# A change to a kernel

A Trainium2 kernel in raw Bass. Each change is traced through the code before it is run; then its result is given, and at the end why.

## The inputs

From the reference program:

~~~python
D_MODEL = 1024
BATCH = 1
SEQ = 256
DEPTH = 2
CHUNK = 64
N_MIXERS = 2
N_ATTN_LAYERS = (DEPTH + 1) // 2
N_REC_LAYERS = DEPTH // 2
N_HEADS = 16
HEAD_DIM = D_MODEL // N_HEADS
LEFT_CHUNKS = 8
BAND_CHUNKS = LEFT_CHUNKS + 1
BAND = BAND_CHUNKS * CHUNK
MAX_REL_DIST = 128
N_REL = 2 * MAX_REL_DIST + 1
NEG_INF = -1e30
D_RNN = D_MODEL
N_RG_BLOCKS = 8
RG_BLOCK = D_RNN // N_RG_BLOCKS
CONV_WIDTH = 4
RG_C = 8.0
D_FF = 4 * D_MODEL
RMS_EPS = 1e-6
DEPTH_2 = 1
HEAD_DIM_2 = 64
ATTN_WIDTH = D_MODEL // 2
N_ATTN_HEADS = ATTN_WIDTH // HEAD_DIM_2
N_KV_HEADS = 2
KV_WIDTH = N_KV_HEADS * HEAD_DIM_2
WINDOW = 128
BLOCK = 128
ROPE_THETA = 500000.0
ROTARY_DIM = HEAD_DIM_2 // 4
POOL_WINDOWS = (2, 4, 8, 16)
N_POOL_GROUPS = len(POOL_WINDOWS)
POOL_WIDTH = D_MODEL // 2
POOL_GROUP_WIDTH = POOL_WIDTH // N_POOL_GROUPS
MIX_WIDTH = ATTN_WIDTH + POOL_WIDTH
IN_WIDTH = ATTN_WIDTH + 2 * KV_WIDTH + POOL_WIDTH
D_FF_2 = 2816
EPS = 1e-6
_drawn_inputs = setup_inputs
def setup_inputs(seed=0):
    out = dict(first_inputs(seed))
    for name, value in second_inputs(seed + 1).items():
        if name != "x":
            out[name + "_2"] = value
    return out
def setup_inputs(seed=0):
    import zlib
    import numpy as np
    out = dict(_drawn_inputs(seed))
    spreads = {}
    factors = {'rec_b_ga': 28.226,
     'rec_b_gx': 8.0,
     'rec_b_o': 4.418,
     'sink_logits_2': 30.501,
     'ffn2_norm_2': 3.067}
    for name, (base, spread) in spreads.items():
        noise = np.random.default_rng([zlib.crc32(name.encode()), seed]).standard_normal(out[name].shape)
        drawn = base * np.exp(spread * noise) if base else spread * noise
        out[name] = jnp.asarray(drawn.astype(out[name].dtype))
    for name, factor in factors.items():
        out[name] = (out[name] * factor).astype(out[name].dtype)
    return out
~~~

## The kernel

This version passes the check below. Parts that the changes do not touch are left out, as marked.

~~~python
from contextlib import ExitStack, contextmanager
import numpy as np
import concourse.bass as bass
from concourse import mybir
F32 = mybir.dt.float32
F32R = mybir.dt.float32r
BF16 = mybir.dt.bfloat16
ACT = mybir.ActivationFunctionType
ALU = mybir.AluOpType
P = 128
S = 256
T = S // P
D = 1024
KB = D // P
EPS = 1e-6
HD = 64
QSCALE = HD ** -0.5
N_HEADS, CHUNK, MAX_REL = 16, 64, 128
CONV = 4
D_FF, D_FF_2 = 4096, 2816
HEADS_2, KV_2, WINDOW, ROT, THETA = 8, 2, 128, 16, 500000.0
POOL_WINDOWS = (2, 4, 8, 16)
PG = len(POOL_WINDOWS)
NEG = -1e30
PIECE = 2048
RING = 3
RAW = 6
LOOK = RING - 1
BODY = 6
VECTORS = [("norm_mix0", 8), ("norm_mlp0", 8), ("norm_mix1", 8), ("norm_mlp1", 8), ("norm_final", 8),
# ... lines 31 to 33 left out
    def __init__(self, count):
        self.count, self.reg = count, None
class Step:
    def __init__(self, c, loop=None, per=0):
        self.c, self.loop, self.per = c, loop, per
    def of(self, mult=1, plus=0):
        return Step(self.c * mult + plus, self.loop, self.per * mult)
    def value(self):
        return self.c if self.loop is None else self.loop.reg * self.per + self.c
    def slot(self, n):
        assert self.loop is None or self.per % n == 0
        return self.c % n
def as_step(x):
    return x if isinstance(x, Step) else Step(x)
class Series:
    def __init__(self, nc, name, unit=1):
        self.sem, self.unit, self.claimed = nc.alloc_semaphore(name), unit, 0
    def claim(self, n):
        self.claimed += n
        return self.claimed - n
class Plan:
    def __init__(self, nc, engines):
        self.queues = {e: [] for e in engines}
        self.done = {e: Series(nc, f"{e}_done") for e in engines}
        self.named, self.loop_now = {}, None
    def op(self, engine, emit, after=(), name=None, signal=None):
        if name:
            assert signal is None and self.loop_now is None and name not in self.named, name
            signal = self.done[engine]
            self.named[name] = (signal, Step(signal.claim(1)))
        self.queues[engine].append((emit, list(after), signal))
    @contextmanager
    def loop(self, count):
        self.loop_now = loop = Loop(count)
        outer, self.queues = self.queues, {e: [] for e in self.queues}
        yield loop
        for e, body in self.queues.items():
            if body:
                outer[e].append((loop, body, None))
        self.queues, self.loop_now = outer, None
    def write(self, engine, e):
        self._write(e, self.queues[engine], {})
    def _write(self, e, entries, met):
        for emit, after, signal in entries:
# ... lines 78 to 97 left out
def steps(plan, first, count, per, body, straight=0):
    turns = (count - straight) // per
    if turns > 1:
        with plan.loop(turns) as loop:
            for k in range(per):
                body(Step(first + k, loop, per))
    else:
        turns = 0
    for k in range(first + turns * per, first + count):
        body(Step(k))
def bcast(ap, *dims):
    return bass.AP(tensor=ap.tensor, offset=ap.offset, ap=[list(ap.ap[0])] + [list(d) for d in dims])
def build(nc, A, out):
    plan = Plan(nc, ("sp", "act", "dve", "pool", "pe"))
    op = plan.op
    def sb(name, shape, dt=F32):
        return nc.alloc_sbuf_tensor(name, shape, dt)[tuple(slice(None) for _ in shape)]
# ... lines 115 to 134 left out
    work = nc.alloc_sbuf_tensor("work", [P, work_bytes // 4], F32)
    bank = [nc.alloc_psum_tensor(f"bank{i}", [P, 512], F32)[:, :] for i in range(8)]
    acc = [[bank[0], bank[1]], [bank[2], bank[3]]]
    RMS_BANK = bank[7]
    def at(kib, *shape):
        n, o = int(np.prod(shape)), int(kib * 256)
        assert (o + n) * 4 <= work_bytes, (kib, shape)
        v = work[:, o:o + n]
        if len(shape) == 1:
            return v
        names = "abcd"[:len(shape)]
        return v.rearrange(f"p ({' '.join(names)}) -> p {' '.join(names)}", **dict(zip(names, shape)))
    def r32(ap):
        return ap.bitcast(F32)
# ... lines 149 to 151 left out
    def col(name, k):
        return cols[:, col_at[name] + k:col_at[name] + k + 1]
    def gain(name):
        return cols[:, col_at[name]:col_at[name] + KB]
    landed = [Series(nc, f"landed{i}", 16) for i in range(RAW)]
# ... lines 157 to 164 left out
    acc_done = Series(nc, "acc_done")
    turned = Series(nc, "turned")
# ... lines 167 to 172 left out
    def load(name, dst, src, engine="pool", after=()):
        const_in[name] = Series(nc, f"in_{name}", 16)
        op(engine, lambda e: e.dma_start(dst, src), after=after, signal=const_in[name])
    def has(name):
        return (const_in[name], 0)
    class Stream:
        n = 0
    def u_src(w, cstep):
        v = w.rearrange("(k p) c -> p k c", p=P)
        return lambda: v[:, :, bass.ds(cstep.value(), 2 * P)]
    def d_src(w, rstep):
        return lambda: w[bass.ds(rstep.value(), 2 * P), :].rearrange("(k p) c -> p k c", p=P)
    def load_piece(n, src, kind):
        n, slot = as_step(n), as_step(n).slot(RAW)
        dst = raw[slot].rearrange("p (k c) -> p k c", k=KB if kind == "U" else 2)
        op("sp", lambda e: e.dma_start(dst, src()), after=[(lo_done, n.of(1, -RAW))] if free(n, RAW) else [],
           signal=landed[slot])
    def free(n, ring):
        return n.loop is not None or n.c >= ring
    def split_hi(n):
        n = as_step(n)
        s, r = n.slot(RING), n.slot(RAW)
        after = [(landed[r], Step(n.c // RAW, n.loop, n.per // RAW))]
        if free(n, RING):
            after.append((used, n.of(1, -RING)))
        op("act", lambda e: e.activation(w_hi[s], raw[r], ACT.Copy), after=after, signal=hi_done)
    def split_lo(n):
        n = as_step(n)
        s, r = n.slot(RING), n.slot(RAW)
        op("dve", lambda e: e.tensor_tensor(w_lo[s], raw[r], r32(w_hi[s]), ALU.subtract),
           after=[(hi_done, n)], signal=lo_done)
    def split_piece(n):
        if as_step(n).loop is not None or as_step(n).c < TOTAL:
            split_hi(n), split_lo(n)
    def split_now(n):
        return [(hi_done, n), (lo_done, n)]
    def u_piece(n, dst, after=(), after_k=None, between=None, freed=None):
# ... lines 210 to 212 left out
        def block(k):
            def emit(e):
                for b in range(2):
                    o = dst[:, b * S:(b + 1) * S]
                    for i, (w, x) in enumerate(((whi, xT_hi), (whi, xT_lo), (wlo, xT_hi))):
                        last = e.matmul(o, w[:, k, b * P:(b + 1) * P], x[:, k, :],
                                        start=(k == 0 and b == 0 and i == 0), stop=(k == KB - 1 and i == 2),
                                        skip_group_check=True)
                return last
            return emit
        for k in range(KB):
            op("pe", block(k), after=(list(after) + split_now(n) if k == 0 else []) + (after_k(k) if after_k else []),
               signal=used if k == KB - 1 else None, name=f"{freed}{k}" if freed and k < KB - 1 else None)
            if after_k and turn_later:
# ... lines 227 to 233 left out
        def emit(e):
            for kk in kks:
                xhi, xlo = lhs(kk, t)
                for x, ws in ((xhi, (whi, wlo)), (xlo, (whi,))):
                    for w in ws:
                        for half in halves:
                            mm = e.matmul(acc[t][half], x, w[:, kk, half * 512:(half + 1) * 512],
                                          start=(first and kk == 0 and x is xhi and w is whi),
                                          stop=(last and kk == 1 and x is xlo), skip_group_check=True)
            return mm
        op("pe", emit, after=after, signal=signal)
    def d_piece(n, lhs, first=False, after=()):
        n = as_step(n)
        for t in range(T):
            d_part(n, lhs, t, (0, 1), (0, 1), first, after=list(after) + split_now(n) if t == 0 else (),
                   signal=used if t == T - 1 else None)
    def last_d_pieces(one, two):
        (n1, lhs1, after1), (n2, lhs2, after2) = one, two
        c = acc_done.claim(2)
        d_part(n1, lhs1, 0, (0, 1), (0, 1), after=list(after1) + split_now(n1))
        d_part(n2, lhs2, 0, (0, 1), (0, 1), last=True, after=list(after2) + split_now(n2), signal=acc_done)
        closing.extend([
            lambda: d_part(n1, lhs1, 1, (0,), (0, 1)),
            lambda: d_part(n1, lhs1, 1, (1,), (0, 1), signal=used),
            lambda: d_part(n2, lhs2, 1, (0, 1), (0,), last=True, signal=acc_done),
            lambda: d_part(n2, lhs2, 1, (0,), (1,)),
            lambda: d_part(n2, lhs2, 1, (1,), (1,), last=True, signal=used)])
        return [[(acc_done, c)] * 2, [(acc_done, c + 1), (used, n2)]]
    closing, split_later = [], []
    def close(n=5):
        for part in closing[:n]:
            part()
        del closing[:n]
    vec_rows = at(0, 2, P)
    VEC_ROWS = [P, ncols - P]
    vec_in = [Series(nc, f"vec_in{g}", 16) for g in range(2)]
    for g, n in enumerate(VEC_ROWS):
        op("act", lambda e, g=g, n=n: e.dma_start(vec_rows[0:n, g, :], A["vectors"][g * P:g * P + n, :]),
           signal=vec_in[g])
    x_in = [Series(nc, f"x_in{t}", 16) for t in range(T)]
    for t in range(T):
        op("sp", lambda e, t=t: e.dma_start(h[:, t, :], A["x"][t * P:(t + 1) * P, :]), signal=x_in[t])
    op("pool", lambda e: e.memset(ident, 0.0), name="ident0")
    op("pool", lambda e: e.affine_select(out=ident, in_=ident, compare_op=ALU.not_equal, fill=1.0, base=0,
                                         pattern=[[-1, P]], channel_multiplier=1), after=["ident0"], name="ident")
    op("pool", lambda e: e.memset(ones, 1.0), name="ones")
    op("pool", lambda e: e.memset(minus_half, -0.5), name="minus_half")
    op("pool", lambda e: e.memset(zeros, 0.0), name="zeros")
    op("act", lambda e: e.activation(tiny[:, 0, 0:1], ones[:, 0:1], ACT.Copy), after=["ones"])
    def turn_vectors(g):
        rows = VEC_ROWS[g]
        return lambda e: e.transpose(bank[0][:, g * P:g * P + rows], vec_rows[0:rows, g, :], ident[0:rows, 0:rows])
    for g in range(2):
        op("pe", turn_vectors(g), after=["ident", (vec_in[g], 0)], name=f"vec_turn{g}")
    op("dve", lambda e: e.tensor_copy(cols, bank[0][:, 0:ncols]), after=["vec_turn1"], name="cols")
    norms, turn_later, QS = [], [], 4
    def turn_h(name, gains, acc0=None, scale=1.0, between=None, x_at=4,
               turn_banks=(5, 6, 7, 0)):
        j = len(norms)
        norms.append(name)
        base = turned.claim(QS * T)
        assert x_full.claim(QS * T) == xhi_done.claim(QS * T) == base == QS * T * j
        assert xlo_done[0].claim(QS) == xlo_done[1].claim(QS) == QS * j
        full = at(x_at, QS, 2 * P)
        banks = [bank[i] for i in turn_banks]
        def add(t, q):
            if acc0 is not None:
                op("dve", lambda e: e.scalar_tensor_tensor(
                    out=h[:, t, q * 2 * P:(q + 1) * 2 * P], in0=acc[t][q // 2][:, (q % 2) * 2 * P:(q % 2 + 1) * 2 * P],
                    scalar=scale, in1=h[:, t, q * 2 * P:(q + 1) * 2 * P], op0=ALU.mult, op1=ALU.add),
                    after=[acc0[t][q // 2]], name=f"{name}_h{t}{q}")
        def turn(t, q):
            def emit(e):
                for i in range(2):
                    k = 2 * q + i
                    tr = e.transpose(banks[q][:, i * P:(i + 1) * P], h[:, t, k * P:(k + 1) * P], ident)
                return tr
            have = [f"{name}_h{t}{q}"] if acc0 is not None else [(x_in[t], 0)]
            op("pe", emit, after=have + ["ident"] + ([(x_full, base + q)] if t else []), signal=turned)
        def gained(t, q):
            op("dve", lambda e: e.tensor_tensor(
                full[:, q, :].rearrange("p (k s) -> p k s", k=2),
                banks[q][:, 0:2 * P].rearrange("p (k s) -> p k s", k=2),
                bcast(gains[:, q * 2:q * 2 + 2], [1, 2], [0, P]), ALU.mult),
                after=[(turned, base + QS * t + q), "cols"] + ([(xlo_done[0], QS * j + q)] if t else []),
                signal=x_full)
        def halves(t, q):
            i = base + QS * t + q
            src = full[:, q, :].rearrange("p (k s) -> p k s", k=2)
            hi, lo = (x[:, q * 2:q * 2 + 2, t * P:(t + 1) * P] for x in (xT_hi, xT_lo))
            op("act", lambda e: e.activation(hi, src, ACT.Copy), after=[(x_full, i)], signal=xhi_done)
            op("dve" if t else "pool", lambda e: e.tensor_tensor(lo, src, r32(hi), ALU.subtract),
               after=[(xhi_done, i)], signal=xlo_done[t])
        junk = at(0, D)
        def square(t):
            have = [f"{name}_h{t}3"] if acc0 is not None else [(x_in[t], 0)]
            op("act", lambda e, t=t: e.activation(junk, h[:, t, :], ACT.Square, accum_out=ssq[:, t:t + 1]),
               after=have + ([f"{name}_ss0"] if t else ["cols"]), name=f"{name}_ss{t}")
        for t in range(T):
            add(t, 0)
            for q in range(QS + 1):
                if q + 1 < QS:
                    add(t, q + 1)
                if q < QS:
                    gained(t, q)
                if q:
# ... lines 340 to 346 left out
        square(0), square(1)
        if acc0 is None:
            for t in range(T):
                for q in range(QS):
                    turn(t, q)
        else:
# ... lines 353 to 359 left out
            turn(1, 1)
            turn_later.extend([lambda q=q: turn(1, q) for q in range(2, QS)])
        for t in range(T):
            make_rstd(f"{name}_r{t}", t, f"{name}_ss{t}")
            last = f"{name}_r{t}"
            if between is not None:
                op("dve", lambda e, t=t: e.scalar_tensor_tensor(
                    out=h[:, t, :], in0=h[:, t, :], scalar=rstd[:, t:t + 1], in1=between, op0=ALU.mult,
                    op1=ALU.mult),
                   after=[last, f"{name}_ss{t}", (turned, base + QS * t + QS - 1), has("norm_final")],
                   name=f"{name}_n{t}")
                op("act", lambda e, t=t: e.activation(junk, h[:, t, :], ACT.Square,
# ... lines 372 to 380 left out
    def make_rstd(name, i, ss):
        v = rstd[:, i:i + 1]
        op("pool", lambda e: e.tensor_scalar(v, ssq[:, i:i + 1], 1.0 / D, EPS, ALU.mult, ALU.add), after=[ss],
           name=f"{name}_v")
        op("pool", lambda e: e.tensor_tensor(v, v, minus_half, ALU.pow), after=[f"{name}_v", "minus_half"],
           name=name)
    def spread_rms(name):
        for t in range(T):
            op("pe", lambda e, t=t: e.matmul(RMS_BANK[:, t * P:(t + 1) * P], ones[:, 0:P], diag[:, t, :],
                                             start=True, stop=True),
               after=[f"{name}_diag{t}", "ones", (xlo_done[1], QS * len(norms) - 1)], name=f"{name}_spread{t}")
        op("dve", lambda e: e.tensor_copy(rms, RMS_BANK[:, 0:S]), after=[f"{name}_spread{T - 1}"],
           name=f"{name}_rms")
    def x_block_ready(j):
        return lambda k: [(xlo_done[t], QS * (j - 1) + k // 2) for t in range(T)]
    def rms_pair():
        return bcast(rms, [0, 2], [1, S])
    def pair(ap):
        return ap.rearrange("p (b s) -> p b s", b=2)
    def feed_forward(name, ups, down, width, straight=0):
        pairs, nu = width // (2 * P), len(ups)
        each, n0, bufs = nu + 1, Stream.n, (3 if nu == 1 else 2)
        b_zt, b_zf = z_t.claim(pairs), z_f.claim(pairs)
        b_zg = z_g.claim(pairs) if nu == 2 else 0
        b_hi, b_lo = zhi_done.claim(pairs), zlo_done.claim(pairs)
        j = len(norms)
        tmp = [at(0, 2 * S), at(2, 2 * S), at(4, 2 * S)]
        def ups_at(p):
            return Step(n0) if p.loop is None and p.c == 0 else p.of(each, n0 - 1)
        def d_at(p):
            return p.of(each, n0 + each - 1) if p.loop is None and p.c == pairs - 1 \
                else p.of(each, n0 + 2 * each - 2)
        def psum_of(p, i):
            return bank[4 + p.slot(bufs) * nu + i]
        def up(p):
            n = ups_at(p)
            for i, w in enumerate(ups):
                load_piece(n.of(1, i), u_src(w, p.of(2 * P)), "U")
            for i in range(nu):
                after = []
                if free(p, bufs):
                    after = [(z_t, p.of(1, b_zt - bufs))]
                first = p.loop is None and p.c == 0 and i == 0
                u_piece(n.of(1, i), psum_of(p, i), after=after, after_k=x_block_ready(j) if first else None)
        def down_of(p):
            n = d_at(p)
            load_piece(n, d_src(down, p.of(2 * P)), "D")
            s = p.slot(bufs)
            return n, lambda kk, t: (z_hi[:, s, kk * S + t * P:kk * S + (t + 1) * P],
                                     z_lo[:, s, kk * S + t * P:kk * S + (t + 1) * P]), \
                [(zhi_done, p.of(1, b_hi)), (zlo_done, p.of(1, b_lo))]
# ... lines 432 to 465 left out
        def turn(p):
            up(p)
            n, lhs, after = down_of(p.of(1, -1))
            d_piece(n, lhs, after=after)
            n = ups_at(p)
            for i in range(each - 1):
                split_piece(n.of(1, i + LOOK))
            finish_z(p)
            split_piece(n.of(1, each - 1 + LOOK))
# ... lines 475 to 487 left out
    def project(name, w, order, ready):
        n0, pieces = Stream.n, []
        for m, i in enumerate(order):
            load_piece(n0 + m, d_src(w, Step(i * 2 * P)), "D")
            pieces.append((Step(n0 + m), lambda kk, t, i=i: (xT_hi[:, 2 * i + kk, t * P:(t + 1) * P],
                                                             xT_lo[:, 2 * i + kk, t * P:(t + 1) * P]), ready(i)))
            if m < len(order) - 2:
                d_piece(*pieces[m][:2], first=(m == 0), after=pieces[m][2])
            if m < len(order) - 1:
                split_piece(n0 + m + LOOK)
        split_later.append(n0 + len(order) - 1 + LOOK)
        Stream.n += len(order)
        return last_d_pieces(*pieces[-2:])
    def attention(name, pairs, widths, masks, qT, kT, v, o, pt, pp, ready, sinks=False, stage_mask=None):
        A_ = {k: Series(nc, f"{name}_{k}") for k in
# ... lines 503 to 508 left out
        def prev(series, j, n=1, plus=0):
            return [(series, j.of(n, plus))] if j.loop is not None or j.c * n + plus >= 0 else []
        def split_qk(j):
            for i, (x, xh, xl) in enumerate(((qT, q_hi, q_lo), (kT, k_hi, k_lo))):
                op("act", lambda e, x=x, xh=xh: e.activation(xh, x[:, bass.ds(j.value(), 1), :].squeeze(1)
                                                             if j.loop else x[:, j.c, :], ACT.Copy),
                   after=prev(A_["s"], j, 2, -1) + ready, signal=A_["qkhi"])
                op("dve", lambda e, x=x, xh=xh, xl=xl: e.tensor_tensor(
                    xl, x[:, bass.ds(j.value(), 1), :].squeeze(1) if j.loop else x[:, j.c, :], r32(xh),
                    ALU.subtract), after=[(A_["qkhi"], j.of(2, i))], signal=A_["qklo"])
        def scores(j):
            for hd in range(2):
                r = slice(hd * HD, (hd + 1) * HD)
                def emit(e, r=r, hd=hd):
                    for t in range(T):
                        dst = bank[4 + hd][:, off[t]:off[t] + widths[t]]
                        for i, (q_, k_) in enumerate(((q_hi, k_hi), (q_hi, k_lo), (q_lo, k_hi))):
                            mm = e.matmul(dst, q_[r, t * P:(t + 1) * P], k_[r, 0:widths[t]], start=(i == 0),
                                          stop=(i == 2))
                    return mm
                op("pe", emit, after=[(A_["qklo"], j.of(2, 1))] + prev(A_["tm"], j, 4, 2 * hd - 3),
                   signal=A_["s"])
# ... lines 531 to 544 left out
                def sink_of(e):
                    s_ = sink[:, bass.ds(j.of(2, hd).value(), 1)] if j.loop else sink[:, j.c * 2 + hd:j.c * 2 + hd + 1]
                    return s_
# ... lines 548 to 555 left out
        def exps(j, hd):
            for t in range(T):
                sl = slice(off[t], off[t] + widths[t])
                c = 2 * hd + t
                op("act", lambda e, sl=sl, c=c: e.activation(pp[hd][:, sl], pp[hd][:, sl], ACT.Exp,
                                                             bias=nm[:, c:c + 1], accum_out=sm[:, c:c + 1]),
                   after=[(A_["nm"], j.of(2, hd))], signal=A_["ex"] if t == T - 1 else None)
            if sinks and hd == 1:
                op("act", lambda e: e.activation(es, sd, ACT.Exp), after=[(A_["sd"], j.of(4, 3))],
                   signal=A_["es"])
        def turn_weights(j):
            for hd in range(2):
                def emit(e, hd=hd):
                    for i, (t, kt) in enumerate(tiles):
                        a = off[t] + kt * P
                        tr = e.transpose(bank[6 + hd][:, i * P:(i + 1) * P], pp[hd][:, a:a + P], ident)
                    return tr
                op("pe", emit, after=[(A_["ex"], j.of(2, hd))] + prev(A_[f"pt{hd}"], j, 1, -1),
                   signal=A_["tr"])
        def copy_turned(j, hd):
            n = len(tiles) * P
            after = [(A_["tr"], j.of(2, hd))] + prev(A_["pv"], j, 1, -1)
            if hd:
                op("act", lambda e: e.activation(pt[hd][:, 0:n], bank[6 + hd][:, 0:n], ACT.Copy), after=after,
                   signal=A_["pt1"])
            else:
                op("dve", lambda e: e.tensor_copy(pt[hd][:, 0:n], bank[6 + hd][:, 0:n]), after=after,
                   signal=A_["pt0"])
        def apply_weights(j):
            def emit(e):
                for hd in range(2):
                    for t in range(T):
                        mine = [(i, kt) for i, (tt, kt) in enumerate(tiles) if tt == t]
                        for m, (i, kt) in enumerate(mine):
                            src = v[:, kt, bass.ds(j.of(P).value(), P)] if j.loop else \
                                v[:, kt, j.c * P:(j.c + 1) * P]
                            mm = e.matmul(bank[0][:, (2 * hd + t) * P:(2 * hd + t + 1) * P],
                                          pt[hd][:, i * P:(i + 1) * P], src, start=(m == 0),
                                          stop=(m == len(mine) - 1))
                return mm
            op("pe", emit, after=[(A_["pt0"], j), (A_["pt1"], j)] + prev(A_["o"], j, 1, -1) + ready,
               signal=A_["pv"])
        def recips(j):
            done = [(A_["ex"], j.of(2, 1))]
            if sinks:
                op("dve", lambda e: e.tensor_tensor(sm, sm, es, ALU.add), after=done + [(A_["es"], j)],
                   signal=A_["sa"])
                done = [(A_["sa"], j)]
            op("dve", lambda e: e.reciprocal(rc, sm), after=done + prev(A_["o"], j, 1, -1), signal=A_["rc"])
        def store_o(j):
            def emit(e):
                dst = o[:, bass.ds(j.value(), 1), :, :].squeeze(1) if j.loop else o[:, j.c, :, :]
                return e.tensor_tensor(dst.rearrange("p t (h d) -> p h t d", h=2),
                                       bass.AP(tensor=bank[0].tensor, offset=bank[0].offset,
                                               ap=[list(bank[0].ap[0]), [2 * P + HD, 2], [P, 2], [1, HD]]),
                                       bcast(rc, [2, 2], [1, 2], [0, HD]), ALU.mult)
            op("dve", emit, after=[(A_["pv"], j), (A_["rc"], j), (A_["qklo"], j.of(2, 1))], signal=A_["o"])
# ... lines 613 to 615 left out
        def side(j):
            if stage_mask:
                op("pool", lambda e: stage_mask(e, j), after=prev(A_["tm"], j, 4, -1) + ready, signal=A_["msk"])
            if sinks:
                op("pool", lambda e: e.tensor_copy(sink_pair, sink[:, bass.ds(j.of(2).value(), 2)] if j.loop
                                                   else sink[:, 2 * j.c:2 * j.c + 2]),
                   after=prev(A_["sd"], j, 4, -1) + [has("sink")], signal=A_["sx"])
        def turn(j, more):
            side(j)
            scores(j)
            before = j.of(1, -1)
            have_before = j.loop is not None or j.c > 0
            if have_before:
                recips(before)
                turn_weights(before)
            if more:
                split_qk_act(j.of(1, 1))
            if have_before:
                copy_turned(before, 1)
            mask_and_max(j, 0)
            exps(j, 0)
            if have_before:
                copy_turned(before, 0)
            mask_and_max(j, 1)
            exps(j, 1)
            if more:
                split_qk_dve(j.of(1, 1))
            if have_before:
                apply_weights(before)
                store_o(before)
        def split_qk_act(j):
            q = plan.queues["dve"]
            k = len(q)
            split_qk(j)
            held.extend(q[k:])
            del q[k:]
        def split_qk_dve(j):
            plan.queues["dve"].extend(held)
            held.clear()
# ... lines 655 to 670 left out
            def emit(e, m=m, dst=dst):
                for i in range(4):
                    tr = e.transpose(dst[:, i * P:(i + 1) * P], o[:, 2 * m + i // 2, i % 2, :], ident)
                return tr
# ... lines 675 to 684 left out
    TOTAL = 4 + 8 + 4 + 2 * (D_FF // 256) + 8 + 4 + 2 * (D_FF // 256) + 3 * (D_FF_2 // 256) + 5 + 4 \
        + 3 * (D_FF_2 // 256)
    for n in range(LOOK):
        split_piece(n)
    turn_h("L0", gain("norm_mix0"), x_at=40, turn_banks=(5, 6, 7, 4))
    ER, FAR = 384, 2 * MAX_REL
    table, er = at(2, FAR + 1), at(4, ER)
    load("rel", table[0:N_HEADS, :], A["rel"], engine="pool")
    op("dve", lambda e: e.tensor_copy(er[0:N_HEADS, 0:FAR], table[0:N_HEADS, 1:FAR + 1]), after=[has("rel")],
       name="er_near")
    op("dve", lambda e: e.tensor_copy(er[0:N_HEADS, FAR:ER], bcast(table[0:N_HEADS, FAR:FAR + 1], [0, ER - FAR])),
       name="er_far")
    er_dram = nc.dram_tensor("er_scratch", [N_HEADS, ER], F32, kind="Internal").ap()
# ... lines 698 to 700 left out
    load("bias", falling, bass.AP(tensor=er_dram.tensor, offset=0, ap=[[1, P], [ER, N_HEADS], [1, S]]), engine="pool",
         after=[(er_out, 0)])
    op("pool", lambda e: e.tensor_copy(bias, falling[:, :, ::-1]), after=[has("bias")], name="bias_rising")
    op("pool", lambda e: e.memset(bias[0:CHUNK, :, S - CHUNK:], NEG), after=["bias_rising"], name="bias")
    load("gate_a", gate_w[:, 0], A["w_ga"].rearrange("n c e -> c n e"), engine="pool")
# ... lines 706 to 714 left out
    def small(fn, extra_after=()):
        prior = [chain[-1]] if chain else ["cols"]
        chain.append(f"sp{len(chain)}")
        op("dve", fn, after=prior + list(extra_after), name=chain[-1])
    small(lambda e: e.tensor_scalar(sp[0], a_, -1.0, None, ALU.mult))
    small(lambda e: e.tensor_tensor(sp[1], a_, sp[0], ALU.min))
    op("act", lambda e: e.activation(sp[2], sp[1], ACT.Exp), after=[chain[-1]], name="sp_exp")
    small(lambda e: e.tensor_scalar(sp[3], sp[2], 2.0, None, ALU.add), ["sp_exp"])
    small(lambda e: e.reciprocal(sp[4], sp[3]))
    small(lambda e: e.tensor_tensor(sp[3], sp[2], sp[4], ALU.mult))
    small(lambda e: e.tensor_tensor(sp[4], sp[3], sp[3], ALU.mult))
    TERMS = 9
    small(lambda e: e.tensor_scalar(sp[5], sp[4], 1.0 / (2 * TERMS + 1), 1.0 / (2 * TERMS - 1), ALU.mult, ALU.add))
    for m in range(TERMS - 2, -1, -1):
        small(lambda e: e.tensor_tensor(sp[5], sp[5], sp[4], ALU.mult))
        small(lambda e, m=m: e.tensor_scalar(sp[5], sp[5], 1.0 / (2 * m + 1), None, ALU.add))
    small(lambda e: e.tensor_tensor(sp[5], sp[5], sp[3], ALU.mult))
    small(lambda e: e.tensor_scalar(sp[0], sp[0], 0.0, None, ALU.max))
    small(lambda e: e.scalar_tensor_tensor(out=sp[5], in0=sp[5], scalar=2.0, in1=sp[0], op0=ALU.mult, op1=ALU.add))
    small(lambda e: e.tensor_scalar(spp, sp[5], 8.0, None, ALU.mult))
    small(lambda e: e.tensor_scalar(spn, sp[5], -8.0, None, ALU.mult))
    small(lambda e: e.tensor_tensor(gg, cols[:, col_at["norm_final"]:col_at["norm_final"] + KB],
                                    cols[:, col_at["ffn1_norm"]:col_at["ffn1_norm"] + KB], ALU.mult))
    def vec(name, i=0):
        return cols[:, col_at[name] + i * KB:col_at[name] + (i + 1) * KB]
    small(lambda e: e.tensor_tensor(conv_bias, vec("conv_w"), vec("conv_w", 1), ALU.add))
    for tap in range(2, CONV):
        small(lambda e, tap=tap: e.tensor_tensor(conv_bias, conv_bias, vec("conv_w", tap), ALU.add))
    small(lambda e: e.tensor_tensor(conv_bias, conv_bias, vec("b_in"), ALU.mult))
    small(lambda e: e.tensor_tensor(conv_bias, conv_bias, vec("conv_b"), ALU.add))
    w_qkv = A["w_qkv"]
    qT, kT, v = at(24, KB, S), at(32, KB, S), None
    j0 = len(norms)
    acc0 = project("v", w_qkv[:, 2 * D:3 * D], range(4),
                   lambda i: [(xlo_done[t], QS * (j0 - 1) + i) for t in range(T)])
    close()
    v = vbuf = sb("v", [P, T, D])
    for t in range(T):
        for half in range(2):
            op("act", lambda e, t=t, half=half: e.activation(v[:, t, half * 512:(half + 1) * 512], acc[t][half],
                                                             ACT.Copy, scale=rstd[:, t:t + 1]),
               after=[acc0[t][half], f"L0_r{t}"], name=f"v{t}{half}")
    split_piece(split_later.pop())
    spread_rms("L0")
# ... lines 759 to 764 left out
        to = (qT if p < 4 else kT)[:, 2 * (p % 4):2 * (p % 4) + 2, :]
        op("dve", lambda e, to=to, dst=dst, p=p: e.scalar_tensor_tensor(
            out=to, in0=pair(dst), scalar=QSCALE if p < 4 else 1.0, in1=rms_pair(), op0=ALU.mult, op1=ALU.mult),
           after=[(used, n0 + p), "L0_rms"] + ([chain[-1], "bias_rising"] if p == 0 else []), signal=z_t)
    Stream.n += 8
    stage = sb("stage", [P, 2, S])
    def stage_bias(e, j):
        src = bias[:, bass.ds(j.of(2).value(), 2), :] if j.loop else bias[:, 2 * j.c:2 * j.c + 2, :]
        return e.tensor_copy(stage, src)
    pp = [at(0, 384), at(1.5, 384)]
    pt = [at(3, 384), at(4.5, 384)]
    mb = attention("a1", KB, [P, S], lambda hd, t: stage[:, hd, S - [P, S][t]:], qT, kT, v,
                   o=qT.rearrange("p j (t c) -> p j t c", t=T), pt=pt, pp=pp,
                   ready=[(z_t, b_zt + 7), "v11", "bias", "L0_ss1"],
                   stage_mask=stage_bias)
    a0 = project("wo", A["w_o"], range(4), lambda i: [(mix_lo, mb + i)])
    turn_h("M0", gain("norm_mlp0"), a0)
    a0 = feed_forward("M0", [A["w1"][0]], A["w2"][0], D_FF)
    turn_h("L1", gain("norm_mix1"), a0)
    BP = S + CONV - 1
    xb, xc, rr, nt = at(4, KB, BP), at(13, KB, S), at(21, KB, S), at(29, KB, S)
    ig, sq = [at(37 + i, S) for i in range(2)], [at(39 + i, S) for i in range(2)]
    bo = at(41, D)
    load("b_o", bo, bass.AP(tensor=A["b_o"].tensor, offset=A["b_o"].offset, ap=[[0, P], [1, D]]), after=["L1_h13"])
    for t in range(T):
        op("pool", lambda e, t=t: e.tensor_tensor(h[:, t, :], h[:, t, :], bo, ALU.add),
           after=[has("b_o"), (turned, QS * T * len(norms) - 1), f"L1_ss{t}"], name=f"h_bo{t}")
    op("dve", lambda e: e.tensor_scalar(xb[:, :, 0:CONV - 1],
                                        bcast(cols[:, col_at["b_in"]:col_at["b_in"] + 1], [1, KB], [0, CONV - 1]),
                                        -1.0, None, ALU.mult),
       after=["L1_ss1", (xlo_done[1], QS * len(norms) - 1)], name="conv_pad")
    w_in = A["w_in"]
    n0, b_zt, j1 = Stream.n, z_t.claim(8), len(norms)
    def x_pair(p):
        op("dve", lambda e: e.tensor_tensor(xb[:, 2 * p:2 * p + 2, CONV - 1:], pair(bank[4 + p % 3]), rms_pair(),
                                            ALU.mult), after=[(used, n0 + p), "L1_rms", "L1_ss1"], signal=z_t)
    def conv(p):
        for n in (2 * p, 2 * p + 1):
            op("pool", lambda e, n=n: e.tensor_scalar(xc[:, n, :], xb[:, n, 0:S], col("conv_w", n),
                                                      conv_bias[:, n:n + 1], ALU.mult, ALU.add),
               after=[(z_t, b_zt + p), "conv_pad"], name=f"conv{n}_0")
        for n in (2 * p, 2 * p + 1):
            for tap in range(1, CONV):
                op("dve", lambda e, n=n, tap=tap: e.scalar_tensor_tensor(
                    out=xc[:, n, :], in0=xb[:, n, tap:tap + S], scalar=col("conv_w", tap * KB + n), in1=xc[:, n, :],
                    op0=ALU.mult, op1=ALU.add), after=[f"conv{n}_{tap - 1}"], name=f"conv{n}_{tap}")
    def gates(n):
        dst = bank[n % 4]
        def emit(e):
            e.matmul(dst[:, 0:S], gate_w[:, 0, n, :], xc[:, n, :], start=True, stop=True)
            return e.matmul(dst[:, S:2 * S], gate_w[:, 1, n, :], xc[:, n, :], start=True, stop=True)
        op("pe", emit, after=[f"conv{n}_{CONV - 1}", has("gate_a"), has("gate_x")] +
           ([f"ig{n - 4}"] if n >= 4 else []), name=f"gates{n}")
        op("act", lambda e: e.activation(rr[:, n, :], dst[:, 0:S], ACT.Sigmoid, bias=col("b_ga", n)),
           after=[f"gates{n}", chain[-1]], name=f"r{n}")
        op("act", lambda e: e.activation(ig[n % 2], dst[:, S:2 * S], ACT.Sigmoid, bias=col("b_gx", n)),
           after=[f"bx{n - 2}"] if n >= 2 else [], name=f"ig{n}")
        op("act", lambda e: e.activation(nt[:, n, :], rr[:, n, :], ACT.Tanh, scale=spp[:, n:n + 1]),
           after=[f"r{n}"], name=f"nt{n}")
        op("pool", lambda e: e.tensor_tensor(xc[:, n, :], xc[:, n, :], ig[n % 2], ALU.mult), after=[f"ig{n}"],
           name=f"bx{n}")
    def decays():
        for n in range(KB):
            op("act", lambda e, n=n: e.activation(rr[:, n, :], rr[:, n, :], ACT.Exp, scale=spn[:, n:n + 1]),
               after=[f"nt{n}"], name=f"a{n}")
            op("pool", lambda e, n=n: e.tensor_tensor(sq[n % 2], rr[:, n, :], rr[:, n, :], ALU.mult),
               after=[f"a{n}"] + ([f"m{n - 2}"] if n >= 2 else []), name=f"sq{n}")
            op("dve", lambda e, n=n: e.scalar_tensor_tensor(out=nt[:, n, :], in0=sq[n % 2], scalar=1.0,
                                                            in1=nt[:, n, :], op0=ALU.add, op1=ALU.mult),
               after=[f"sq{n}"], name=f"m{n}")
    def scans():
        for n in range(KB):
            op("act", lambda e, n=n: e.activation(nt[:, n, :], nt[:, n, :], ACT.Sqrt), after=[f"m{n}"],
               name=f"mult{n}")
            op("dve" if n < KB // 2 else "pool", lambda e, n=n: e.tensor_tensor(xc[:, n, :], xc[:, n, :],
                                                                                nt[:, n, :], ALU.mult),
               after=[f"mult{n}", f"bx{n}"], name=f"b{n}")
            op("dve", lambda e, n=n: e.tensor_tensor_scan(nt[:, n, :], rr[:, n, :], xc[:, n, :], 0.0, ALU.mult,
                                                          ALU.add), after=[f"b{n}"], name=f"hs{n}")
    def y_pair(p):
        op("dve", lambda e: e.tensor_tensor(xb[:, 2 * p:2 * p + 2, 0:S], pair(bank[[5, 6, 7, 4][p]]), rms_pair(),
                                            ALU.mult),
           after=[(used, n0 + 4 + p)] + [f"conv{n}_{CONV - 1}" for n in range(2 * p, 2 * p + 2)], signal=z_t)
    def mixed(p):
        for n in (2 * p, 2 * p + 1):
            op("act", lambda e, n=n: e.activation(xb[:, n, 0:S], xb[:, n, 0:S], ACT.Gelu_apprx_tanh,
                                                  bias=col("b_in", KB + n)), after=[(z_t, b_zt + 4 + p)],
               name=f"y{n}")
            op("dve", lambda e, n=n: e.tensor_tensor(xc[:, n, :], xb[:, n, 0:S], nt[:, n, :], ALU.mult),
               after=[f"y{n}", f"hs{n}"], name=f"o{n}")
        for n in (2 * p, 2 * p + 1):
            op("act", lambda e, n=n: e.activation(xT_hi[:, n, :], xc[:, n, :], ACT.Copy),
               after=[f"o{n}", f"xT_read{n}" if n < KB - 1 else (used, n0 + 7)], signal=mix_hi)
            op("dve", lambda e, n=n: e.tensor_tensor(xT_lo[:, n, :], xc[:, n, :], r32(xT_hi[:, n, :]), ALU.subtract),
               after=[(mix_hi, mbr + n)], signal=mix_lo)
    mbr = mix_hi.claim(KB)
    assert mix_lo.claim(KB) == mbr
    def rec_piece(m, leave=None, convolve=None, gate=None):
        load_piece(n0 + m, u_src(w_in, Step(m * 2 * P)), "U")
        if m + LOOK < 8:
            split_hi(n0 + m + LOOK)
        if leave:
            leave(m - 1 if m <= 4 else m - 5)
        if m + LOOK < 8:
            split_lo(n0 + m + LOOK)
        if convolve:
            conv(m - 1)
        after = [(z_t, b_zt + m - 3)] if m == 3 else []
        between = {3: lambda: gates(2 * m - 4), 6: lambda: gates(2 * m - 3)} if gate else None
        u_piece(n0 + m, bank[4 + m % 3] if m < 4 else bank[[5, 6, 7, 4][m - 4]], after=after +
                ([(z_t, b_zt + {4: 1, 5: 2, 6: 2, 7: 3}[m])] if m >= 4 else []) +
                (["L1_rms"] if m == 6 else []),
                after_k=x_block_ready(j1) if m == 0 else None, between=between, freed="xT_read" if m == 7 else None)
    rec_piece(0)
    spread_rms("L1")
    rec_piece(1, x_pair, True)
    rec_piece(2, x_pair, True, True)
    rec_piece(3, x_pair, True, True)
    rec_piece(4, x_pair, True, True)
    rec_piece(5, y_pair, False, True)
    decays()
    rec_piece(6, y_pair)
    split_piece(n0 + 8)
    scans()
    rec_piece(7, y_pair)
    mixed(0)
    split_piece(n0 + 9)
    y_pair(3)
    mixed(1), mixed(2), mixed(3)
    Stream.n += 8
    a0 = project("rec_wo", A["rec_w_o"], range(4), lambda i: [(mix_lo, mbr + 2 * i + 1)])
    turn_h("M1", gain("norm_mlp1"), a0)
    nf = at(8, D)
    load("norm_final", nf, bass.AP(tensor=A["norm_final"].tensor, offset=A["norm_final"].offset,
                                   ap=[[0, P], [1, D]]), after=["M1_h13"])
    a0 = feed_forward("M1", [A["w1"][1]], A["w2"][1], D_FF)
    turn_h("F1", gg, a0, between=nf)
    a0 = feed_forward("F1", [A["f1_gate"], A["f1_up"]], A["f1_down"], D_FF_2)
    turn_h("X", gain("mix_norm"), a0, scale=0.5)
    q2, k2, v2 = at(24, 4, S), at(28, 4, S), vbuf.rearrange("p t (a b) -> p t a b", a=2)[:, :, 0, :]
    cs_t, mats, mask2 = at(18, 2, S), at(20, 5, P), at(32, T, S)
    pc, csum, dd = at(4, PG, S), at(8, 9 * 32 + 3)[:, 0:S + 17], [at(10 + i, S) for i in range(2)]
    inv, kv = at(36, PG, 2, S), at(12, 2 * S)
    qf, tq = at(14, 2 * S), at(16, 2 * S)
    load("tables", cs_t, A["rope"], after=["X_h13"])
    load("mats", mats, A["mats"], after=["X_h13"])
    load("mask2", mask2, A["mask2"], after=["X_h13"])
    load("inv", inv.rearrange("p g w s -> p (g w s)"),
         bass.AP(tensor=A["inv"].tensor, offset=A["inv"].offset, ap=[[0, P], [1, PG * 2 * S]]), after=["X_h13"])
    w2_in = A["w_in2"]
    j2, n0, b_zt = len(norms), Stream.n, z_t.claim(5)
    first_col = [768, 1024, 512, 0, 256]
    def mix_piece(m):
        load_piece(n0 + m, u_src(w2_in, Step(first_col[m])), "U")
        u_piece(n0 + m, bank[4 + m % 3], after=[(z_t, b_zt + m - 3)] if m >= 3 else [],
                after_k=x_block_ready(j2) if m == 0 else None)
        split_piece(n0 + m + LOOK)
    def leave(m, dst, scale=1.0, after=()):
        op("dve", lambda e: e.scalar_tensor_tensor(out=dst, in0=pair(bank[4 + m % 3]), scalar=scale, in1=rms_pair(),
                                                   op0=ALU.mult, op1=ALU.mult),
           after=[(used, n0 + m), "X_rms", "X_ss1"] + list(after), signal=z_t)
    op("pool", lambda e: e.memset(csum[:, 0:9], 0.0), after=["X_ss1", (xlo_done[1], QS * len(norms) - 1)], name="csum0")
    def pool_group(g):
        half = POOL_WINDOWS[g] // 2
        op("dve", lambda e: e.tensor_tensor_scan(csum[:, 9:9 + S], ones, pc[:, g, :], 0.0, ALU.mult, ALU.add),
           after=[(z_t, b_zt + g // 2), "csum0"] + ([f"d{g - 1}_2"] if g else []), name=f"cs{g}_0")
        op("dve", lambda e: e.tensor_copy(csum[:, 9 + S:17 + S], bcast(csum[:, 8 + S:9 + S], [0, 8])),
           after=[f"cs{g}_0"], name=f"cs{g}_1")
        for w in range(2):
# ... lines 934 to 937 left out
            op("pool", lambda e, w=w: e.tensor_tensor(dd[w], dd[w], inv[:, g, w, :], ALU.mult),
               after=[has("inv"), f"d{g}_{1 + w}"], name=f"e{g}_{w}")
        op("pool", lambda e: e.tensor_tensor(dd[0], dd[0], dd[1], ALU.add), after=[f"e{g}_0", f"e{g}_1"],
           name=f"mean{g}")
        op("pool", lambda e: e.tensor_tensor(pc[:, g, :], dd[0], pc[:, g, :], ALU.subtract), after=[f"mean{g}"],
           name=f"pool{g}")
    def pool_product(g):
        op("pe", lambda e: e.matmul(bank[2 + g // 2][:, (g % 2) * S:(g % 2 + 1) * S], pool_w[:, g, :], pc[:, g, :],
                                    start=True, stop=True), after=[f"pool{g}", has("pool_w")], name=f"pool_y{g}")
    cos, sin = cs_t[:, 0, :], cs_t[:, 1, :]
    def two(ap):
        return bcast(ap, [0, 2], [1, S])
# ... lines 950 to 960 left out
    for g in range(KV_2):
        def emit(e, g=g):
            e.matmul(bank[g][:, 0:S], mats[:, 1 + 2 * g, :], kv[:, 0:S], start=True, stop=True)
            return e.matmul(bank[g][:, S:2 * S], mats[:, 2 + 2 * g, :], kv[:, 0:S], start=True, stop=True)
        op("pe", emit, after=[(z_t, b_zt + 2), has("mats")], name=f"k_rot{g}")
    for t in range(T):
        op("pe", lambda e, t=t: e.transpose(bank[7][:, t * P:(t + 1) * P], kv[:, S + t * P:S + (t + 1) * P], ident),
# ... lines 968 to 974 left out
    for g in range(KV_2):
        op("dve", lambda e, g=g: e.tensor_tensor(tq[:, 0:S], bank[g][:, 0:S], cos, ALU.mult),
           after=[f"k_rot{g}", has("tables")] + ([f"k2_{g - 1}"] if g else []), name=f"kc{g}")
        op("dve", lambda e, g=g: e.tensor_tensor(tq[:, S:2 * S], bank[g][:, S:2 * S], sin, ALU.mult), name=f"ks{g}")
        op("dve", lambda e, g=g: e.tensor_tensor(k2[:, 2 * g:2 * g + 2, :], two(tq[:, 0:S]), two(tq[:, S:2 * S]),
                                                 ALU.add), after=[f"kc{g}", f"ks{g}"], name=f"k2_{g}")
    def rope_q(m):
        i = m - 3
        leave(m, pair(qf), scale=QSCALE, after=["k2_1"] if i == 0 else ["q2_0", "qsin0"])
        op("pe", lambda e: e.matmul(bank[i], mats[:, 0, :], qf, start=True, stop=True),
           after=[(z_t, b_zt + m), "k2_1"], name=f"q_rot{i}")
        op("dve", lambda e: e.tensor_tensor(q2[:, 2 * i:2 * i + 2, :], pair(qf), two(cos), ALU.mult),
           after=[(z_t, b_zt + m)], name=f"qcos{i}")
        op("dve", lambda e: e.tensor_tensor(pair(tq), pair(bank[i]), two(sin), ALU.mult), after=[f"q_rot{i}"],
           name=f"qsin{i}")
        op("dve", lambda e: e.tensor_tensor(q2[:, 2 * i:2 * i + 2, :], q2[:, 2 * i:2 * i + 2, :], pair(tq), ALU.add),
           after=[f"qcos{i}", f"qsin{i}"], name=f"q2_{i}")
    mix_piece(4)
# ... lines 993 to 1007 left out
    ma = attention("a2", HEADS_2 // 2, [S, S], lambda hd, t: mask2[:, t, :], q2, k2, v2,
                   o=q2.rearrange("p j (t c) -> p j t c", t=T), pt=pt2, pp=pp2,
                   ready=["q2_1", "v2_11", has("mask2"), "pool3"], sinks=True)
    a0 = project("w_out", A["w_out"], [2, 3, 0, 1],
                 lambda i: [(mix_lo, mp + 2 * (i - 2) + 1)] if i >= 2 else [(mix_lo, ma + i)])
    turn_h("F2", gain("ffn2_norm"), a0)
    load("norm_last", nf, bass.AP(tensor=A["norm_last"].tensor, offset=A["norm_last"].offset,
                                  ap=[[0, P], [1, D]]), after=["F2_h13"])
    a0 = feed_forward("F2", [A["f2_gate"], A["f2_up"]], A["f2_down"], D_FF_2, straight=2)
# ... lines 1017 to 1038 left out
        def _(e):
            plan.write("sp", e)
        @block.scalar
        def _(e):
            plan.write("act", e)
        @block.vector
        def _(e):
            plan.write("dve", e)
        @block.gpsimd
        def _(e):
            plan.write("pool", e)
        @block.tensor
        def _(e):
            plan.write("pe", e)
# ... lines 1053 to 1083 left out
def kernel(**inputs):
    import concourse.bacc as bacc
    from concourse.bass_utils import run_bass_kernel_spmd
    def flat(name, *shape):
        return np.ascontiguousarray(inputs[name]).reshape(shape)
# ... lines 1089 to 1110 left out
    A = {k: nc.dram_tensor(f"in_{k}", a.shape, F32, kind="ExternalInput").ap() for k, a in arrays.items()}
    out = nc.dram_tensor("out", (1, S, D), F32, kind="ExternalOutput").ap()
# ... lines 1113 to 1116 left out
~~~

## The check

Each version is built for the chip and then run in the instruction-level simulator with its race detector on. The run must end, and the outputs must be finite and agree with the reference within bounds. A version can fail by a data race, a semaphore race, a deadlock, NaN or inf, wrong values, a read of memory that it has not written, or a refusal by the build. The simulator fills memory that was never written with NaN and refuses most reads of bytes that still belong to an earlier tile.

## Change 1, to the kernel above

~~~diff
--- before.py
+++ after.py
@@ -786,9 +786,6 @@
     ig, sq = [at(37 + i, S) for i in range(2)], [at(39 + i, S) for i in range(2)]
     bo = at(41, D)
     load("b_o", bo, bass.AP(tensor=A["b_o"].tensor, offset=A["b_o"].offset, ap=[[0, P], [1, D]]), after=["L1_h13"])
-    for t in range(T):
-        op("pool", lambda e, t=t: e.tensor_tensor(h[:, t, :], h[:, t, :], bo, ALU.add),
-           after=[has("b_o"), (turned, QS * T * len(norms) - 1), f"L1_ss{t}"], name=f"h_bo{t}")
     op("dve", lambda e: e.tensor_scalar(xb[:, :, 0:CONV - 1],
                                         bcast(cols[:, col_at["b_in"]:col_at["b_in"] + 1], [1, KB], [0, CONV - 1]),
                                         -1.0, None, ALU.mult),
@@ -832,10 +829,12 @@
             op("dve", lambda e, n=n: e.scalar_tensor_tensor(out=nt[:, n, :], in0=sq[n % 2], scalar=1.0,
                                                             in1=nt[:, n, :], op0=ALU.add, op1=ALU.mult),
                after=[f"sq{n}"], name=f"m{n}")
-    def scans():
+    def roots():
         for n in range(KB):
             op("act", lambda e, n=n: e.activation(nt[:, n, :], nt[:, n, :], ACT.Sqrt), after=[f"m{n}"],
                name=f"mult{n}")
+    def scans(blocks):
+        for n in blocks:
             op("dve" if n < KB // 2 else "pool", lambda e, n=n: e.tensor_tensor(xc[:, n, :], xc[:, n, :],
                                                                                 nt[:, n, :], ALU.mult),
                after=[f"mult{n}", f"bx{n}"], name=f"b{n}")
@@ -885,12 +884,19 @@
     decays()
     rec_piece(6, y_pair)
     split_piece(n0 + 8)
-    scans()
-    rec_piece(7, y_pair)
+    roots()
+    scans(range(0, 4))
+    rec_piece(7)
     mixed(0)
+    scans(range(4, 8))
     split_piece(n0 + 9)
+    y_pair(2)
+    mixed(1)
     y_pair(3)
-    mixed(1), mixed(2), mixed(3)
+    mixed(2), mixed(3)
+    for t in range(T):
+        op("pool", lambda e, t=t: e.tensor_tensor(h[:, t, :], h[:, t, :], bo, ALU.add),
+           after=[has("b_o"), (turned, QS * T * len(norms) - 1), f"L1_ss{t}"], name=f"h_bo{t}")
     Stream.n += 8
     a0 = project("rec_wo", A["rec_w_o"], range(4), lambda i: [(mix_lo, mbr + 2 * i + 1)])
     turn_h("M1", gain("norm_mlp1"), a0)
~~~

### Trace

1. Hunks in order.
- Hunk 1 removes the two pool ops `h_bo0` and `h_bo1` that stood right after the `b_o` load. They read `bo` (work KiB 41 to 45) and read and write `h[:, t, :]`.
- Hunk 2 splits `scans()` into `roots()`, with the eight ACT square roots on `nt` (`mult{n}`), and `scans(blocks)`, with `b{n}` (dve for n<4, pool for n>=4) and `hs{n}` (dve).
- Hunk 3 reorders the end. `roots()` and `scans(range(0, 4))` come before `rec_piece(7)`, which loses its `y_pair` argument. Then come `mixed(0)`, `scans(range(4, 8))`, `split_piece(n0 + 9)`, `y_pair(2)`, `mixed(1)`, `y_pair(3)`, `mixed(2)`, `mixed(3)`, and last the two `h_bo` ops on pool. It touches banks 4 and 7, series `z_t`, `used`, `mix_hi`, `mix_lo`, and `h`.

2. Waits removed early on pool with hunk 1. Each was `has("b_o")`, `(turned, QS * T * len(norms) - 1)` and `L1_ss{t}`. Did a following pool op lean on them? The next pool ops are `conv{n}_0`, which wait `(z_t, b_zt + p)` and `conv_pad`. `conv_pad` itself waits `L1_ss1` and the last `xlo_done[1]`, and `x_pair` waits `L1_rms` and `L1_ss1`. The writes to `xc` (KiB 13 to 21) therefore still come after the L1 reads of `junk` (0 to 4) and `full` (4 to 8). The conv ops name their own waits.

3. `bo` now stays live longer. Do other buffers of the recurrent layer cover KiB 41 to 45? `xb` starts at 4 and ends near 12.1, `xc` 13 to 21, `rr` 21 to 29, `nt` 29 to 37, `ig` 37 to 39, `sq` 39 to 41. `bo = at(41, D)` starts where `sq[1]` ends. The next printed tenants, `full` at 4, `junk` at 0 and `nf` at 8, stay below it. `inv` at 36 to 44 is loaded only after `X_h13`, two norms on. No overlap in the printed part.

4. `roots()` and the split scans: does every wait point at a named op that is queued without a cycle? ACT issues `mult0` to `mult7`, each after `m{n}` from dve, and `decays()` queued those on dve before. Then dve has `b0`, `hs0`, ..., `b3`, `hs3`, with `b{n}` after `mult{n}` and `bx{n}`. Pool gets `b4` to `b7` after its `sq` and `bx` ops, waiting on ACT `mult4` to `mult7`, already queued ahead of `mixed(0)`. dve `hs4` waits `b4`. No circle appears here.

5. `rec_piece(7)` without `leave`. For m=7, `m + LOOK` is 9, so no split happens inside. The piece's bank is `[5, 6, 7, 4][3]` = 4, and it waits `(z_t, b_zt + 3)`, the signal of `x_pair(3)`, which read bank 4+3%3 = 4. So bank 4 is drained before the write. `y_pair(2)` reads bank 7 after `(used, n0 + 6)`. Piece 6 wrote bank 7 and nothing rewrites it before `y_pair(2)` in the printed order. The `z_t` order on dve remains `y_pair(0)` (in piece 5), `y_pair(1)` (piece 6), `y_pair(2)`, `y_pair(3)`, so indices `b_zt+4` to `b_zt+7` keep their meaning.

6. Queue order around `mixed`. `mixed(0)`: ACT `y0`, `y1`, wait `z_t` index `b_zt+4`. dve `o0`, `o1` wait `y{n}` and `hs{n}`, with `hs0`, `hs1` from the first scans. ACT hi copies wait `o{n}` and `xT_read{n}`, which PE signals in piece 7. PE piece 7 needs its split, queued at m=5. `split_piece(n0 + 9)` waits `(used, n0 + 6)` and a load which waits `lo_done` of n0+3. `mixed(1)` uses `hs2`, `hs3` and `y_pair(1)`; `mixed(2)` and `mixed(3)` use `hs4` to `hs7` and the late `y_pair`s. The mix counters run n = 0 to 7 in order, so `mbr + n` matches. No deadlock found.

7. The moved `h_bo{t}`: they write `h[:, t, :]` on pool, after `b4` to `b7` in the pool queue. Who touches `h` next? `turn_h("M1", ..., a0)` runs `add(t, q)` on dve: `out=h[:, t, q * 2 * P:...]`, `in1=h[:, t, ...]`, with `after=[acc0[t][q // 2]]` alone. Is there an indirect chain from `h_bo` to `acc0[0][0]`?
- `acc0[0][0]` is `(acc_done, c)`, signalled by PE `d_part` of the last piece, t=0.
- PE waits `ready(i)`, which is `(mix_lo, mbr + 2 * i + 1)`, and `split_now(n)`, which is `hi_done` (ACT) and `lo_done` (dve).
- `mix_lo` is dve after `mix_hi` (ACT), after `o{n}` (dve), after `y{n}` and `hs{n}`. `hs4` to `hs7` wait pool's `b4` to `b7`.
- The weight loads run on `sp` and wait only `lo_done`.

8. Pool's named ops signal `done["pool"]`. In the version before, `h_bo0` and `h_bo1` had smaller places in that count than `b7`, so waiting for `b7` included them. After the change `b7` comes first, and `h_bo0`, `h_bo1` take the next two counts. The highest pool count reached through step 7's chain is that of `b7`, two short. The old protection was a side effect of the queue position and has gone with the move.

9. Could another wait cover it? No printed `after` list names `h_bo0` or `h_bo1`. Pool's later ops, `halves(0, q)` with `xlo_done[0]` and `make_rstd`, do stand behind `h_bo` on pool, but they follow from `M1_h00`: `halves` needs `gained`, which needs `turn`, which needs `M1_h0q`. They cannot order the first add. Parts of `turn_h` and `_write` are left out; the printed `add` shows its whole wait list. Engines run independent instruction streams that synchronize only through semaphores, per the Trainium skill's architecture overview, so time on the clock does not count as order.

10. Result of that pair: pool `h_bo0` reads and writes `h[:, 0, :]`, and dve `M1_h00` reads and writes `h[:, 0, 0:256]`, with nothing between. If the add came first, a lost update would also give wrong values. Pool probably finishes long before the projection's matmuls do, so values would likely still be right.

11. Weighing. Banks, slots, counters and queue order in the rearranged tail held up. The unordered pair on `h` exists on every schedule as a missing edge, and a race detector should report it whatever the timing; wrong values are only possible. The forecast is a data race on `h` between `h_bo{t}` on pool and `M1_h{t}{q}` on dve.

Verdict before the run: it fails with a data race (chance of passing: 4 in 100).

### Result

The version failed with a data race.

~~~text
RaceCondition: Single-core race (core 0)
READ(h) without proper synchronization with prior op WRITE(h) which is Pool instruction #87, but this READ is only synchronized with Pool instructions through #86.
Prior Instruction I-3120 :  PL TensorTensor wait:S[turned]>=24 out=[dt.float32@h_set:[[2048, 128], [1, 1024]]] in=[dt.float32@h_set:[[2048, 128], [1, 1024]], dt.float32@work_set+10496:[[12032, 128], [1, 1024]]] op=AluOpType.add  update:S[pool_done]++1
Current Instruction I-2106 : DVE TensorScalarPtr wait:S[acc_done]>=7 out=[dt.float32@h_set:[[2048, 128], [1, 256]]] in=[dt.float32@bank0_set:[[512, 128], [1, 256]], 1, dt.float32@h_set:[[2048, 128], [1, 256]]] op0=AluOpType.mult reverse0=False op1=AluOpType.add reverse1=False apply_transpose=False is_tensor_scalar_addr=False is_scalar_tensor_tensor=True is_tensor_tensor_scan=False negate_second_output=False  update:S[dve_done]++1
~~~

## Trying a fix

Steps 7 and 8 found this fault: I-3120 is pool `h_bo0`, Pool #87; I-2106 is `M1_h00`, whose order reaches only #86, `b7`. The add itself needs an edge to `h_bo{t}`, which keeps the moved ops in place.

~~~diff
--- before.py
+++ after.py
@@ -302,5 +302,5 @@
                     out=h[:, t, q * 2 * P:(q + 1) * 2 * P], in0=acc[t][q // 2][:, (q % 2) * 2 * P:(q % 2 + 1) * 2 * P],
                     scalar=scale, in1=h[:, t, q * 2 * P:(q + 1) * 2 * P], op0=ALU.mult, op1=ALU.add),
-                    after=[acc0[t][q // 2]], name=f"{name}_h{t}{q}")
+                    after=[acc0[t][q // 2]] + ([f"h_bo{t}"] if name == "M1" else []), name=f"{name}_h{t}{q}")
         def turn(t, q):
             def emit(e):
~~~

Each `M1` add waits for the bias add on its own half of `h`, so both the read and the write are ordered. The pool ops need only the `b_o` load, L1 work and the queue through `b7`, none of which waits for M1, so no circle forms. The name exists before `turn_h` is called, and no count moves. The remaining risk is a fault in the rearranged tail that the first message hid; its banks and counters recount correctly. Chance of passing: 92 in 100.

The patched version passed the check.

The run confirms that the missing order stood between `h_bo{t}` and M1's adds, and shows no second fault; the patched version was not run on a chip. The patch cures the fault with a true wait per half of `h`. Only the first add of each half needs it, since the rest follow on dve.

## Why change 1 failed

The deciding rule comes from the Trainium skill's architecture overview: engines synchronize only through semaphores, and unsynchronized access to the same memory is a real hazard. In the passing kernel the `h_bo` ops sat ahead of `b7` on Pool, so the waits that reached `b7` covered them too. The chip would lack the order as well. Whether timing would expose it there is not known.

The trace in hindsight. Step 8 decided it: `b7` now precedes both `h_bo` ops, so the chain falls one count short of `h_bo0` and two short of `h_bo1`.

Step 10 is false in "If the add came first, a lost update would also give wrong values". An add that ran wholly first loses nothing in `h`. An update is lost only when the two overlap, and the other harm is M1's `turn` or `square` reading `h` without `bo`.

Step 2 is false in "the L1 reads of `junk`": `junk` is the output of the ACT squares, and no printed op reads it. Its verdict on the conv ops does not rest on this.

Step 9 leaned on `turn_h` and `_write`, partly left out, and the message settles that doubt. The patched version keeps the same rearranged tail and passes, so the check found no fault in the banks, counters and queue order of steps 3 to 6.

To carry over. When an op is moved later on its engine's queue, check which later accesses on other engines were ordered after it only through a following op's count on that queue, and whether any wait still reaches its new count.
